# Two-layer sequence model: gated recurrence with causal attention, then state-space mixing

A Trainium2 kernel in Tile, and a series of changes to it. Each change is traced through the code, then its result is given.

The first layer runs convolution gates and a compressed-key attention, the second a chunked state-space scan, and each layer ends in an output product and a layer norm. Most matrix products use float32r high and low parts in three TensorE passes, `pv` in two, into eight one-bank `ps` tiles. Python code emits every instruction in order, and `later` with `tick` defers steps by a number of units, so that score banks, exponentials, transposes and the `pv` products of different groups interleave. In `phase_attn` the 32 entries of `GROUPS` are taken in turn; `ready` holds key blocks that can be transposed, and `flow` holds up to `LAG` transposed blocks before `pv` uses them. The framework places the waits from the order in which the code writes and reads each tile, including the DRAM tiles such as `D["y0"]`, so a read must stand after its write in the emitted code.

## The inputs

The reference program's inputs, by name, type and shape:

~~~text
x: float32 [1, 2048, 1024]
positions: int32 [1, 2048]
ab_w_in: float32 [1, 1024, 1952]
ab_conv_w: float32 [1, 4, 512]
ab_conv_b: float32 [1, 512]
ab_gate_a_w: float32 [1, 8, 64, 64]
ab_gate_a_b: float32 [1, 512]
ab_gate_x_w: float32 [1, 8, 64, 64]
ab_gate_x_b: float32 [1, 512]
ab_lambda: float32 [1, 512]
mla_q_norm: float32 [1, 256]
mla_kv_norm: float32 [1, 128]
mla_w_uq: float32 [1, 256, 768]
mla_w_ukv: float32 [1, 128, 1024]
ab_w_out: float32 [1, 1024, 1024]
ab_ln_g: float32 [1, 1024]
ab_ln_b: float32 [1, 1024]
ssd_w_in: float32 [1, 1024, 5152]
ssd_conv_w: float32 [1, 4, 3072]
ssd_conv_b: float32 [1, 3072]
ssd_dt_bias: float32 [1, 32]
ssd_a_log: float32 [1, 32]
ssd_d: float32 [1, 32]
ssd_norm: float32 [1, 2048]
ssd_w_out: float32 [1, 2048, 1024]
ssd_ln_g: float32 [1, 1024]
ssd_ln_b: float32 [1, 1024]
~~~

## The kernel

This version passes the check below. Parts that the changes do not touch are left out, as marked.

~~~python
import math
from contextlib import ExitStack
import concourse.bass as bass
import concourse.tile as tile
from concourse import mybir
F32 = mybir.dt.float32
F32R = mybir.dt.float32r
I32 = mybir.dt.int32
AF = mybir.ActivationFunctionType
ALU = mybir.AluOpType
AX = mybir.AxisListType
P = 128
SEQ = 2048
DM = 1024
CH = 512
NCH = SEQ // CH
KB = DM // P
NT = SEQ // P
ALPHA = (2.0 * 2) ** 0.25
NEG = -2.0 ** 100
SCALE = 96 ** -0.5
C_ID, C_TRI, C_ONE = 0, 128, 256
C_FREQ, C_PH, C_TURN = 384, 416, 448
NCST = 480
V_CW, V_CB, V_BA, V_BX, V_LAM, V_QN, V_KN = 0, 16, 20, 24, 28, 32, 34
NV0 = 35
GROUPS = [(pr, c, e) for pr in range(4) for c in ((3, 1, 0, 2) if pr == 3 else (3, 2, 1, 0)) for e in range(2)]
EL, TL, LAG, SLACK = 3, 1, 5, 4
GL, GT, RT = 3, 3, 5
DONE, AT, ST, LA = 3, 1, 2, 2
VB = 2
SP, F1, F2 = 4, 6, 3
VISITS = ([(t, (0,)) for t in range(F1 + F2)] + [(t, (1,)) for t in range(F1 + F2)]
          + [(t, (0, 1)) for t in range(F1 + F2, NT)])
XS = (2, 3, 6, 7, 8, 9, 4, 5, 0, 1)
class K:
    def __init__(self, tc, A, out, dbg=None):
        self.tc, self.nc, self.A, self.out, self.dbg = tc, tc.nc, A, out, dbg or {}
        self.defer = []
        self.unit = 0
    def later(self, lag, fn):
        self.defer.append((self.unit + lag, fn))
    def tick(self):
        self.unit += 1
        while True:
            due = [d for d in self.defer if d[0] <= self.unit]
            if not due:
                return
            d = due[0]
            self.defer.remove(d)
            d[1]()
    def flush(self):
        while self.defer:
            self.tick()
# ... lines 55 to 61 left out
    def load_at(self, at, slot, src, lag=3, eng=None, rows=None):
        nc, box = self.nc, []
        eng = eng or (nc.vector, nc.gpsimd)
        def read():
            st = self.stp.tile([P, 1024], F32, tag="st", name="st")
            nc.sync.dma_start(out=st, in_=src)
            box.append(st)
        def split():
            dst = self.W[:, slot] if isinstance(slot, int) else slot
            hi, lo = dst[:, 0:1024], dst[:, 1024:2048]
            if rows is not None:
                for k in range(2):
                    h, w = slice(512 * k, 512 * k + 512), rows[:, k:k + 1]
                    nc.scalar.activation(out=hi[:, h], in_=box[0][:, h], func=AF.Copy, scale=w)
                    nc.vector.scalar_tensor_tensor(out=lo[:, h], in0=box[0][:, h], scalar=w, in1=hi[:, h].bitcast(F32),
                                                   op0=ALU.mult, op1=ALU.subtract)
                return
            if eng[0] is nc.vector:
                nc.scalar.copy(hi, box[0])
            else:
                nc.gpsimd.tensor_scalar(out=hi, in0=box[0], scalar1=1.0, scalar2=0.0, op0=ALU.mult, op1=ALU.add)
            for k in range(2):
                h = slice(512 * k, 512 * k + 512)
                self.lo(eng[k], lo[:, h], box[0][:, h], hi[:, h])
        self.later(at + lag, split)
        if at:
            self.later(at, read)
        else:
            read()
    def psum(self):
        return self.pp.tile([P, 512], F32, tag="ps", name="ps")
    def lo(self, eng, out, src, hi):
        eng.tensor_tensor(out=out, in0=src, in1=hi.bitcast(F32), op=ALU.subtract)
    def mm3(self, ps, terms):
        n = len(terms)
        for i, ((ah, al), (bh, bl)) in enumerate(terms):
            if i and i % 4 == 0:
                self.tick()
            self.nc.tensor.matmul(ps, ah, bh, start=(i == 0), stop=False)
            self.nc.tensor.matmul(ps, ah, bl, start=False, stop=False)
            self.nc.tensor.matmul(ps, al, bh, start=False, stop=(i == n - 1))
    def load_w(self, slot, src):
        nc = self.nc
        st = self.stp.tile([P, 1024], F32, tag="st", name="st")
# ... lines 106 to 113 left out
    def run(self):
        nc, tc, A = self.nc, self.tc, self.A
        with ExitStack() as ctx:
            dp = ctx.enter_context(tc.tile_pool(name="dram", bufs=1, space=bass.MemoryType.DRAM))
            core = ctx.enter_context(tc.tile_pool(name="core", bufs=1))
            ctx.enter_context(tc.manual_schedule())
            self.W = core.tile([P, 10, 2048], F32R, name="W")
            self.core = core
            self.stp = ctx.enter_context(tc.tile_pool(name="stp", bufs=2))
            self.ring = core.tile([P, 10, 1024], F32R, name="ring")
            self.cst = core.tile([P, NCST], F32, name="cst")
            self.im = core.tile([P, 2, 128], F32R, name="im")
            self.half = core.tile([P, 2], F32, name="half")
            nc.vector.memset(self.half[:, 0:1], -0.5)
            nc.vector.memset(self.half[:, 1:2], 0.5)
            self.ident = self.cst[:, C_ID:C_ID + 128]
            D = self.D = {}
            D["y0"] = dp.tile([NT, P, KB, P], F32, name="d_y0")
            D["sg"] = dp.tile([4, P, SEQ], F32, name="d_sg")
            D["kr"] = dp.tile([NCH, P, 2, 512], F32R, name="d_kr")
            D["q"] = dp.tile([8, NCH, P, 512], F32, name="d_q")
            D["k"] = dp.tile([4, NCH, P, 2, 512], F32R, name="d_k")
            D["x1"] = dp.tile([SEQ, DM], F32, name="d_x1")
            D["x1T"] = dp.tile([NCH, P, KB, 2, 512], F32R, name="d_x1T")
            D["li"] = dp.tile([len(GROUPS), 512], F32, name="d_li")
            D["cs"] = dp.tile([NT, 32, P], F32, name="d_cs")
            D["tab"] = dp.tile([NCH, 4, P, 4, 5, 8], F32, name="d_tab")
            D["y1"] = dp.tile([NT, P, 16, P], F32, name="d_y1")
            self.pp = ctx.enter_context(tc.tile_pool(name="ps", bufs=8, space=bass.MemoryType.PSUM))
            self.layer0()
            with ExitStack() as c2:
                self.l1c = c2.enter_context(tc.tile_pool(name="l1c", bufs=1))
                self.xst = self.l1c.tile([P, 2, 512], F32, name="xst")
                self.o0 = ExitStack()
                self.phase_out0(self.o0.enter_context(tc.tile_pool(name="o0", bufs=2)))
# ... lines 149 to 163 left out
    def xdma(self, c, kp):
        if kp in (0, 2) or self.xall:
            st = self.xsp.tile([P, 2, 512], F32, tag="xs", name="xs", bufs=1 + self.xall)
        else:
            st = self.stp.tile([P, 2, 512], F32, tag="st", name="st")
# ... lines 169 to 176 left out
    def xk(self, c, kb):
        return self.ktile(self.xbase + c * KB + kb)
    def wblk(self, slot, kb):
        w = self.W[:, slot, :]
        return w[:, kb * 128:kb * 128 + 128], w[:, 1024 + kb * 128:1024 + kb * 128 + 128]
    def layer0(self):
        nc, tc, A = self.nc, self.tc, self.A
        self.xbase = 0
        self.nring = 14
        with ExitStack() as c1:
            self.xall = True
            self.xsp = c1.enter_context(tc.tile_pool(name="xsp1", bufs=1))
            self.a1 = c1.enter_context(tc.tile_pool(name="a1", bufs=1))
            self.phase_a1()
            self.a2_begin()
            self.flush()
        with ExitStack() as c2:
            self.ctp = c2.enter_context(tc.tile_pool(name="ctp", bufs=1))
            with ExitStack() as c3:
                self.xall = False
                self.xsp = c3.enter_context(tc.tile_pool(name="xsp2", bufs=1))
                self.a2 = c3.enter_context(tc.tile_pool(name="a2", bufs=2))
                self.phase_a2()
                self.qkv_begin()
                self.flush()
            with ExitStack() as c3:
                self.a3 = c3.enter_context(tc.tile_pool(name="a3", bufs=3))
                self.phase_qkv()
                self.flush()
        with ExitStack() as c2:
            self.at = c2.enter_context(tc.tile_pool(name="at", bufs=1))
            self.prp = lambda: c2.enter_context(tc.tile_pool(name="pr", bufs=2))
            self.phase_attn()
            self.flush()
# ... lines 211 to 223 left out
    def phase_a1(self):
        nc, A, p, v = self.nc, self.A, self.a1, self.nc.vector
        wab = p.tile([P, 4, 2, 2, 128], F32R, name="wab")
        gst = [p.tile([P, 2, 512], F32, tag="aa", name="aa", bufs=2)[:, 0] for _ in range(2)]
        for st in gst:
            nc.gpsimd.memset(st, 0.0)
        ws = self.stp.tile([P, 1024], F32, tag="st", name="st")
        xs = [p.tile([P, 2, 512], F32, tag=k, name=k, bufs=2) for k in ("xc", "r", "ig", "hh")]
# ... lines 232 to 242 left out
        v0 = self.v0 = self.core.tile([P, NV0], F32, name="v0")
# ... lines 244 to 248 left out
        pos = p.tile([P, NT], I32, name="pos")
        nc.sync.dma_start(out=pos, in_=A["pos"])
        nc.sync.dma_start(out=self.cst, in_=A["cst"])
        ns = p.tile([P, 128], F32, name="ns")
        nc.sync.dma_start(out=ns, in_=A["neg"])
        self.posf = self.core.tile([P, NT], F32, name="posf")
        z = p.tile([P, 7, 4], F32, name="z")
# ... lines 256 to 270 left out
        def mask():
            nc.scalar.copy(self.im[:, 0], self.ident)
            nc.scalar.copy(self.im[:, 1], ns)
        self.later(RT, mask)
        halo = p.tile([P, 4, 3], F32, name="halo")
        v.memset(halo, 0.0)
        carry = p.tile([P, 4], F32, name="carry")
        v.memset(carry, 0.0)
        def pair(c, q):
            T = {}
            def alloc():
                for k in ("xc", "sg", "r", "ig", "aa", "hh"):
                    T[k] = p.tile([P, 2, 512], F32, tag=k, name=k, bufs=2)
            def conv(j, ps):
# ... lines 285 to 295 left out
                def split():
                    hl = p.tile([P, 2, 512], F32R, tag="hl", name="hl", bufs=2)
# ... lines 298 to 338 left out
            def tail4():
                sg = T["sg"]
                for j in range(2):
                    nc.sync.dma_start(out=self.D["y0"][4 * c:4 * c + 4, :, 2 * q + j, :].rearrange("t p n -> p t n"),
                                      in_=sg[:, j].rearrange("p (t n) -> p t n", n=P))
            def unit(j, gate):
                u = q * 4 + gate * 2 + j
                if c == 0 and u < 6:
# ... lines 347 to 362 left out
    def load_wc(self, s, at=1):
        nc = self.nc
        box = []
        def read():
            st = self.stp.tile([P, 2, 416], F32, tag="st", name="st")
            nc.sync.dma_start(out=st, in_=self.A["wC"][:, 2 * s:2 * s + 2, :])
            box.append(st)
        def split():
            w = self.W[:, (4, 5, 8, 9)[s], 0:1664].rearrange("p (h k n) -> p h k n", h=2, k=2)
            nc.scalar.copy(w[:, 0], box[0])
# ... lines 373 to 376 left out
    def wc(self, kb):
        w = self.W[:, (4, 5, 8, 9)[kb // 2], 0:1664].rearrange("p (h k n) -> p h k n", h=2, k=2)
        return w[:, 0, kb % 2], w[:, 1, kb % 2]
# ... lines 380 to 383 left out
    def a2_gate_post(self, b, c, ps):
        sg = self.a2.tile([P, 512], F32, tag="sg", name="sg", bufs=2)
# ... lines 386 to 400 left out
    def phase_a2(self):
# ... lines 402 to 404 left out
        self.cT = [self.ctp.tile([P, 2, 3, 512], F32R, name=f"cT{c}") for c in range(NCH)]
        self.wkv = self.ctp.tile([P, 2, 1024], F32R, name="wkv")
        self.rope = self.ctp.tile([P, NT, 64], F32, name="rope")
        def table():
            posf = self.posf
            row = lambda i: self.cst[:, i:i + 32].rearrange("p (o n) -> p o n", o=1).to_broadcast([P, NT, 32])
            ang = p.tile([P, 512], F32, tag="cn", name="cn", bufs=4).rearrange("p (t n) -> p t n", n=32)
            k = p.tile([P, 512], F32, tag="cn", name="cn", bufs=4).rearrange("p (t n) -> p t n", n=32)
# ... lines 413 to 423 left out
        def sines(ang):
# ... lines 425 to 428 left out
            nc.gpsimd.tensor_scalar(out=rope[:, :, 32:48], in0=rope[:, :, 48:64], scalar1=-1.0, scalar2=0.0, op0=ALU.mult, op1=ALU.add)
        def gate(b, c):
            ps = self.a2_gate(b, c)
            self.later(1, lambda: self.a2_gate_post(b, c, ps))
        def ctile(c, t):
# ... lines 434 to 439 left out
            def post():
                s = p.tile([P, 4], F32, tag="ss", name="ss", bufs=4)
                cn = p.tile([P, 512], F32, tag="cn", name="cn", bufs=4)
# ... lines 443 to 446 left out
                nc.gpsimd.tensor_tensor(out=s[:, 0:2], in0=s[:, 2:4], in1=self.half[:, 0:1].to_broadcast([P, 2]), op=ALU.pow)
                def norm():
                    nc.scalar.activation(out=cn[:, 0:256], in_=ps[:, 0:256], func=AF.Copy, scale=s[:, 0:1])
                    nc.scalar.activation(out=cn[:, 256:384], in_=ps[:, 256:384], func=AF.Copy, scale=s[:, 1:2])
                    nc.scalar.copy(cn[:, 384:416], ps[:, 384:416])
                def turn():
                    kk = p.tile([P, 2, 32], F32, tag="kk", name="kk")
                    r, x = self.rope[:, 4 * c + t], cn[:, 384:416]
                    v.tensor_tensor(out=kk[:, 0], in0=x, in1=r[:, 0:32], op=ALU.mult)
                    v.tensor_tensor(out=kk[:, 1, 0:16], in0=x[:, 16:32], in1=r[:, 32:48], op=ALU.mult)
                    v.tensor_tensor(out=kk[:, 1, 16:32], in0=x[:, 0:16], in1=r[:, 48:64], op=ALU.mult)
                    v.tensor_tensor(out=cn[:, 384:512].rearrange("p (a b) -> p a b", a=4),
                                    in0=kk[:, 0:1].to_broadcast([P, 4, 32]), in1=kk[:, 1:2].to_broadcast([P, 4, 32]), op=ALU.add)
# ... lines 460 to 483 left out
    def load_scaled(self, dst_hi, dst_lo, src, g, lag):
        nc = self.nc
        st = self.stp.tile([P, 1024], F32, tag="st", name="st")
        nc.sync.dma_start(out=st, in_=src)
        def split():
            nc.gpsimd.tensor_scalar(out=st, in0=st, scalar1=g, scalar2=0.0, op0=ALU.mult, op1=ALU.add)
            nc.scalar.copy(dst_hi, st)
            self.lo(nc.gpsimd, dst_lo, st, dst_hi)
        self.later(lag, split)
    def stage(self):
        self.cnt += 1
        return self.ring[:, self.cnt % 10, :].rearrange("p (s n) -> p s n", s=2)
    def qkv_begin(self):
# ... lines 497 to 500 left out
        def vunit(tt):
# ... lines 502 to 512 left out
            self.later(1, post)
        def kunit(pr, c):
            ps = self.psum()
            self.mm3(ps, [((self.wkv[:, 0, pr * 128:pr * 128 + 128], self.wkv[:, 1, pr * 128:pr * 128 + 128]),
# ... lines 517 to 534 left out
    def phase_qkv(self):
        nc, p = self.nc, self.a3
        cT, D = self.cT, self.D
        T = {}
        def factors(c):
# ... lines 540 to 542 left out
            t = T[c] = p.tile([P, 512], F32, tag=f"T{c}", name=f"T{c}", bufs=1)
            for e in range(2):
                nc.scalar.activation(out=t[64 * e:64 * e + 64], in_=pt[0:64], func=AF.Copy, scale=SCALE)
        def qunit(h, c):
# ... lines 547 to 549 left out
            def post():
                qf = p.tile([P, 512], F32, tag="qf", name="qf", bufs=4)
# ... lines 552 to 559 left out
        for n, (pr, c, e) in enumerate(GROUPS):
# ... lines 561 to 569 left out
            if n == 16:
                self.split_q(0)
    def load_k(self, pr, kc, e):
        r = slice(64 * e, 64 * e + 64)
        self.nc.sync.dma_start(out=self.ring[r, 4 * e + kc, :].bitcast(F32),
                               in_=self.D["k"][pr, kc, r].bitcast(F32).rearrange("p s n -> p (s n)"))
# ... lines 576 to 581 left out
    def load_q(self, n):
        pr, c, e = GROUPS[n]
        self.qst[n] = self.stp.tile([P, 512], F32, tag="st", name="st")
# ... lines 585 to 589 left out
    def phase_attn(self):
        nc, A, p, v = self.nc, self.A, self.at, self.nc.vector
        vv = self.W[:, 0:8, :].rearrange("p h (k n) -> p h k n", n=128)
        ring, D = self.ring, self.D
        N = len(GROUPS)
        im = self.im
        ptx = p.tile([P, 2, 1024], F32R, name="ptx")
        g, li, y = (p.tile([P, 512], F32, name=k) for k in ("g", "li", "y"))
        half = lambda e: slice(64 * e, 64 * e + 64)
        mx = [p.tile([P, 12], F32, name=f"mx{i}") for i in range(6)]
        sms = [p.tile([P, 8], F32, name=f"ls{i}") for i in range(4)]
        prp = self.prp()
        prob, sums, accs = {}, {}, {}
        ready, flow = [], []
        def scores(n, i):
            pr, c, e = GROUPS[n]
            q = ring[:, 8 + n % 2, :]
            qh, ql = q[:, i * 128:i * 128 + 128], q[:, 512 + i * 128:512 + i * 128 + 128]
            m, banks = mx[(4 * n + i) % 6], {}
            nm = m[:, 4:5] if c else m[:, 0:1]
            if i == 0:
                sums[n] = sms[n % 4]
            ls = sums[n]
            def bank(kc):
                nw = 512 if kc < c else 128 * (i + 1)
                ps = self.psum()
                k = ring[:, 4 * e + kc, :]
                nc.tensor.matmul(ps[:, 0:nw], qh, k[:, 0:nw], start=True, stop=False)
                nc.tensor.matmul(ps[:, 0:nw], qh, k[:, 512:512 + nw], start=False, stop=False)
                nc.tensor.matmul(ps[:, 0:nw], ql, k[:, 0:nw], start=False, stop=kc < c)
                if kc == c:
                    nc.tensor.matmul(ps[:, nw - 128:nw], im[:, 0], im[:, 1], start=False, stop=True)
                v.tensor_reduce(out=m[:, kc:kc + 1], in_=ps[:, 0:nw], axis=AX.X, op=ALU.max, negate=True)
                banks[kc] = ps, nw
                if kc == 0:
                    if c:
                        v.tensor_reduce(out=nm, in_=m[:, 0:c + 1], axis=AX.X, op=ALU.min)
                    for b in range(c + 1):
                        self.later(b + EL, lambda b=b: expo(c - b))
            def expo(b):
                if n not in prob:
                    while ready and ready[0][0] < n - 1:
                        trans()
                    prob[n] = prp.tile([P, 7424], F32, tag="pr", name="pr")
                ps, nw = banks[b]
                o = 512 * c * i + 64 * i * (i + 1) + 512 * b
                acc = m[:, 6 + b:7 + b] if c else ls[:, i:i + 1]
                nc.scalar.activation(out=prob[n][:, o:o + nw], in_=ps[:, 0:nw], func=AF.Exp, bias=nm, accum_out=acc)
                if b == 0:
                    if i == 3:
                        ready.extend((n, kb) for kb in range(4 * c + 4))
                    self.later(1, total)
            def total():
                if c:
                    v.tensor_reduce(out=ls[:, i:i + 1], in_=m[:, 6:7 + c], axis=AX.X, op=ALU.add)
                if i == 3:
                    v.reciprocal(out=ls[:, 4:8], in_=ls[:, 0:4])
                    sums.pop(n)
                    self.later(1, lambda: nc.sync.dma_start(out=D["li"][n].rearrange("(i p) -> p i", p=P), in_=ls[:, 4:8]))
            return [lambda kc=kc: bank(kc) for kc in range(c, -1, -1)]
        def trans():
            n, kb = ready.pop(0)
            pr, c, e = GROUPS[n]
            i0 = max(0, kb - 4 * c)
            ps = self.psum()
            for i in range(i0, 4):
                o = 512 * c * i + 64 * i * (i + 1) + kb * 128
                nc.tensor.transpose(ps[:, i * 128:i * 128 + 128], prob[n][:, o:o + 128], self.ident)
            self.cnt += 1
            k = self.cnt % 6
            hl = self.W[:, 8 + k // 2, k % 2 * 1024:k % 2 * 1024 + 1024] if k < 4 else ptx[:, k - 4]
            hl = hl.rearrange("p (s n) -> p s n", s=2)
            w = slice(128 * i0, 512)
            self.later(TL, lambda: nc.scalar.copy(hl[:, 0, w], ps[:, w]))
            self.later(TL + 1, lambda: self.lo(v, hl[:, 1, w], ps[:, w], hl[:, 0, w]))
            flow.append((n, kb, hl, w))
            if kb == 4 * c + 3:
                prob[n] = None
            if len(flow) > LAG:
                pv()
            self.tick()
        def pv():
            n, kb, hl, w = flow.pop(0)
            pr, c, e = GROUPS[n]
            nkb = 4 * c + 4
            if kb == 0:
                accs[n] = self.psum()
            if kb == nkb - 2:
                nc.sync.dma_start(out=li[half(e)], in_=D["li"][n].partition_broadcast(64))
                nc.sync.dma_start(out=g[half(e)], in_=D["sg"][pr, half(e), c * 512:c * 512 + 512])
            acc = accs[n]
            for s in range(2):
                nc.tensor.matmul(acc[:, w], vv[:, 2 * pr + e, kb], hl[:, s, w],
                                 start=(kb == 0 and s == 0), stop=(kb == nkb - 1 and s == 1))
            if kb == nkb - 1:
                r, o = half(e), half(1 - e)
                def copy():
                    nc.scalar.copy(y[r], acc[o])
                    nc.gpsimd.tensor_tensor(out=g[r], in0=g[r], in1=li[r], op=ALU.mult)
                def add():
                    v.tensor_tensor(out=y[r], in0=y[r], in1=acc[r], op=ALU.add)
                    accs.pop(n)
                def fin():
                    nc.gpsimd.tensor_tensor(out=y[r], in0=y[r], in1=g[r], op=ALU.mult)
                def store():
                    nc.sync.dma_start(out=D["y0"][4 * c:4 * c + 4, r, 4 + pr, :].rearrange("t p n -> p t n"),
                                      in_=y[r].rearrange("p (t n) -> p t n", n=P))
                self.later(1, copy)
                self.later(2, add)
                self.later(3, fin)
                self.later(5, store)
        for n in range(N):
            pr, c, e = GROUPS[n]
            su = [b for i in range(4) for b in scores(n, i)]
            for i, s in enumerate(su):
                s()
                self.tick()
                if i == 1 and n + 1 < N:
                    self.split_q(n + 1)
                if i == 2 and n + 2 < N:
                    self.load_q(n + 2)
                for _ in range(-(-len(ready) // (len(su) - i + SLACK))):
                    trans()
            if pr < 3:
                self.load_k(pr + 1, c, e)
            k = n - (N - 9)
            if 0 <= k < 6:
                self.load_at(0, k, A["wo0"][k], 7, (nc.gpsimd, nc.gpsimd))
        k, old, ws = 0, True, []
        def last_w(i):
            nc.scalar.copy(self.W[:, 6 + i, 0:1024], ws[i])
            self.lo(v, self.W[:, 6 + i, 1024:2048], ws[i], self.W[:, 6 + i, 0:1024])
        def read_w():
            for i in range(2):
                ws.append(self.stp.tile([P, 1024], F32, tag="st", name="st"))
                nc.sync.dma_start(out=ws[i], in_=A["wo0"][6 + i])
        todo = [(0, read_w), (1, lambda: [self.out0_load(tt) for tt in range(4)]),
                (6, lambda: self.out0_split(0)), (8, lambda: self.out0_split(1))]
        while ready or flow or any(d[1].__qualname__.endswith("expo") for d in self.defer):
            while todo and todo[0][0] <= k:
                todo.pop(0)[1]()
            if old and k > 3 and not any(x[0] < N - 1 for x in ready + flow):
                old = False
                self.later(2, lambda: last_w(0))
            k += 1
            if ready:
                trans()
            else:
                if flow:
                    pv()
                self.tick()
        for _, fn in todo:
            fn()
        if old:
            last_w(0)
        last_w(1)
        ps = self.out0_ps = [self.psum(), self.psum()]
        for hf in range(2):
            self.out0_mm(ps[hf], 0, hf, 0, 4)
            self.tick()
        for hf in range(2):
            self.out0_mm(ps[hf], 0, hf, 4, 8)
            self.tick()
    def out0_load(self, tt):
        self.nc.sync.dma_start(out=self.ring[:, 6 + tt % 4, :].bitcast(F32),
                               in_=self.D["y0"][tt].rearrange("p k n -> p (k n)"))
    def out0_split(self, tt):
        nc, r = self.nc, 2 * (tt % 3)
        src = self.ring[:, 6 + tt % 4, :].bitcast(F32)
        nc.scalar.copy(self.ring[:, r, :], src)
        for k, eng in enumerate((nc.vector, nc.gpsimd)):
            h = slice(512 * k, 512 * k + 512)
            self.lo(eng, self.ring[:, r + 1, h], src[:, h], self.ring[:, r, h])
# ... lines 763 to 770 left out
    def phase_out0(self, p):
        nc, A, D = self.nc, self.A, self.D
        gb = p.tile([P, 2, DM], F32, name="gb", bufs=1)
        nc.sync.dma_start(out=gb, in_=A["ln0"].partition_broadcast(P))
        xs = {}
        def load_x(tt):
            x = p.tile([P, DM], F32, tag="x", name="x", bufs=4)
            nc.sync.dma_start(out=x, in_=A["x"][tt * P:tt * P + P, :])
            xs[tt] = x, p.tile([P, 20], F32, tag="bn", name="bn", bufs=4)
        def unit(tt, half):
# ... lines 781 to 792 left out
            self.later(2, post)
            def scale(x, s):
                self.layernorm(x, s, gb)
                nc.sync.dma_start(out=D["x1"][tt * P:tt * P + P, :], in_=x)
                self.later(4, lambda: turn(x))
            def turn(x):
                c, t = divmod(tt, 4)
                st = []
                for hf in range(2):
                    pt = self.psum()
                    for j in range(4):
                        kb = 4 * hf + j
                        nc.tensor.transpose(pt[:, j * 128:j * 128 + 128], x[:, kb * 128:kb * 128 + 128], self.ident)
                    p3 = pt.rearrange("p (j n) -> p j n", n=128)
                    o = p.tile([P, 4, 2, P], F32R, tag="xt", name="xt", bufs=3)
                    f = self.xst[:, hf].rearrange("p (j n) -> p j n", j=4)
                    nc.scalar.copy(f, p3)
                    nc.scalar.copy(o[:, :, 0], p3)
                    self.lo(nc.gpsimd, o[:, :, 1], f, o[:, :, 0])
                    st.append(o)
                    nc.sync.dma_start(out=D["x1T"][c, :, 4 * hf:4 * hf + 4, :, t * 128:t * 128 + 128].bitcast(F32), in_=o.bitcast(F32))
                self.later(2, lambda: self.dt_tile(p, tt, st))
# ... lines 815 to 832 left out
    def dt_setup(self, p):
        nc, A = self.nc, self.A
        self.wdt = p.tile([P, KB, 64], F32R, name="wdt", bufs=1)
        st = self.stp.tile([P, KB, 32], F32, tag="st", name="st")
# ... lines 837 to 839 left out
        self.dtv = p.tile([P, 2, 32], F32, name="dtv", bufs=1)
        nc.sync.dma_start(out=self.dtv, in_=A["dtv"].partition_broadcast(P))
        nc.scalar.activation(out=self.dtv[:, 1], in_=self.dtv[:, 1], func=AF.Exp)
    def dt_tile(self, p, tt, xt):
# ... lines 844 to 850 left out
        if t == 0:
            self.dtr = p.tile([P, 4, 32], F32, tag="dr", name="dr")
        dr, d = self.dtr, p.tile([64, P], F32, tag="dq", name="dq")
        def post():
            nc.scalar.copy(d, ps[0:64, 0:128])
            self.later(2, turn)
        def turn():
            pt = self.psum()
            nc.tensor.transpose(pt[:, 0:64], d, self.ident[0:64, 0:64])
            def add():
                o = dr[:, t]
                nc.vector.tensor_tensor(out=o, in0=pt[:, 0:32], in1=self.dtv[:, 0], op=ALU.add)
                nc.vector.tensor_tensor(out=o, in0=o, in1=pt[:, 32:64], op=ALU.add)
                if t == 3:
                    self.dt_chunk(p, c, dr)
            self.later(1, add)
        self.later(1, post)
    def dt_chunk(self, p, c, dr):
        nc, D = self.nc, self.D
        z = p.tile([P, 5, 128], F32, tag="dz", name="dz", bufs=1)
        self.softplus(z, dr.rearrange("p t h -> p (t h)"))
        tab = p.tile([P, 4, 4, 5, 8], F32, tag="dtab", name="dtab", bufs=1)
# ... lines 873 to 891 left out
        def turn():
            pt = self.psum()
            for t in range(4):
                nc.tensor.transpose(pt[0:32, t * 128:t * 128 + 128], cs[:, t * 32:t * 32 + 32], self.ident)
            ct = p.tile([32, 512], F32, tag="dct", name="dct", bufs=1)
            nc.scalar.copy(ct, pt[0:32])
            nc.sync.dma_start(out=D["cs"][4 * c:4 * c + 4].rearrange("t h n -> h t n"),
                              in_=ct.rearrange("h (t n) -> h t n", t=4))
            nc.sync.dma_start(out=D["tab"][c].rearrange("g p t k h -> p g (t k h)"),
                              in_=tab.rearrange("p g t k h -> p g (t k h)"))
        self.later(4, sums)
        self.later(6, turn)
    def wslot(self, s):
        return s if s < 4 else (8, 9, 4, 5, 6, 7)[s - 4]
    def ssd_weights(self):
        A = self.A
        for s, at in ((6, 1), (7, 1), (8, 4), (9, 5), (0, 7), (1, 8), (2, 10), (3, 11)):
            self.load_at(at, self.wslot(s), A["w1"][0, s])
    def xslot(self, n, kb):
        return self.ring[:, XS[(KB * n + kb) % 10], :]
# ... lines 912 to 915 left out
    def phase_ssd(self, ctx):
# ... lines 917 to 919 left out
        vec = pc.tile([P, 24, 5], F32, name="vec1")
        nc.sync.dma_start(out=vec, in_=A["vec1"])
        halo = pc.tile([P, 6, 3], F32, name="halo1")
        p = h = dsk = None
        blk = lambda g, s: (g * 4 + s - 6) if s >= 6 else (16 + g if s == 4 else 20 + g)
        N = 4 * NCH
        xslot, load_xk = self.xslot, self.load_xk
        zw = lambda kb, s: self.W[:, kb // 2, s * 1024 + (kb % 2) * 512:s * 1024 + (kb % 2) * 512 + 512]
        G, S = {}, {}
        def table(n):
            g, c = divmod(n, NCH)
            t = S[n]["tab"] = p.tile([P, 4, 5, 8], F32, tag="tab", name="tab", bufs=2)
# ... lines 932 to 952 left out
        def post(n, s, ps):
            g, c = divmod(n, NCH)
            st = S[n]
            if s < 4:
                z = st["z", s] = p.tile([P, 512], F32, tag="z", name="z", bufs=6)
                nc.scalar.activation(out=z, in_=ps, func=AF.Silu)
            elif s >= 6:
                o = st["x", s - 6] = pc.tile([P, 512], F32, tag="xT", name="xT", bufs=7)
                conv(g, s - 6, ps, o)
            else:
                nm = "BC"[s - 4]
                o = st[nm] = pc.tile([P, 512], F32, tag=nm, name=nm, bufs=2)
                conv(g, s, ps, o)
        def pair(n, ss, mid=None, free=None):
            us = [(s, self.psum(), list(terms(n, s))) for s in ss]
            def block(ps, tm, k):
# ... lines 969 to 972 left out
            def done(s, ps):
                self.later(5 if n == 0 and s < 2 else 2, lambda: post(n, s, ps))
# ... lines 975 to 994 left out
        def bc(ap):
            return ap.rearrange("p (h n) -> p h n", h=8)
        hb = lambda a: a.rearrange("p (h o) -> p h o", o=1).to_broadcast([P, 8, 64])
        def step(n, j, t0):
# ... lines 999 to 1002 left out
            R = {}
            def prep():
# ... lines 1005 to 1007 left out
                e = p.tile([P, 8, 128], F32, tag="e", name="e", bufs=2)
                nc.sync.dma_start(out=e, in_=D["cs"][tt, 8 * g:8 * g + 8].partition_broadcast(P))
                R["e"] = e
            def expo():
                dt, cs, ecs, dd, cd = R["t"]
                e = R["e"]
                for hd in range(8):
                    nc.scalar.activation(out=e[:, hd], in_=e[:, hd], func=AF.Relu, scale=-1.0, bias=cs[:, hd:hd + 1])
                nc.scalar.activation(out=e, in_=e, func=AF.Exp, scale=-1.0)
            def turn():
                st = S[n]
                px = R["px"] = self.psum()
                for u in range(4):
                    nc.tensor.transpose(px[:, u * 128:u * 128 + 128], st["x", u][:, tok], self.ident)
                pb = R["pb"] = self.psum()
                nc.tensor.transpose(pb[:, 0:128], st["B"][:, tok], self.ident)
                nc.tensor.matmul(pb[:, 128:256], st["B"][:, tok], st["C"][:, tok], start=True, stop=True)
            def spread():
                dt, cs, ecs, dd, cd = R["t"]
                px, pb = R["px"], R["pb"]
                xs = R["xs"] = p.tile([P, 512], F32, tag="xs", name="xs")
                if not last:
                    t1 = R["t1"] = p.tile([P, 512], F32, tag="t1", name="t1")
                    v.tensor_tensor(out=bc(t1), in0=bc(px), in1=hb(dd), op=ALU.mult)
                bh = R["bh"] = p.tile([P, 2, 128], F32R, tag="bh", name="bh")
                nc.scalar.copy(bh[:, 0], pb[:, 0:128])
                cbm = p.tile([P, 128], F32, tag="cbm", name="cbm")
                v.tensor_tensor(out=cbm, in0=pb[:, 128:256], in1=cst[:, C_TRI:C_TRI + 128], op=ALU.mult)
                self.lo(v, bh[:, 1], pb[:, 0:128], bh[:, 0])
                xf = R["xf"] = p.tile([P, 512], F32, tag="xf", name="xf")
# ... lines 1038 to 1040 left out
                if not first:
                    ch = R["ch"] = p.tile([P, 2, 128], F32R, tag="ch", name="ch")
# ... lines 1043 to 1045 left out
            def split():
                if not last:
                    xd = R["xd"] = p.tile([P, 2, 512], F32R, tag="xd", name="xd")
                    nc.scalar.copy(xd[:, 0], R["t1"])
                    self.lo(v, xd[:, 1], R["t1"], xd[:, 0])
                    if not first:
                        nc.gpsimd.tensor_tensor(out=bc(h), in0=bc(h), in1=hb(R["t"][4]), op=ALU.mult)
            def products():
                ch, xf = R.get("ch"), R["xf"]
                py = R["py"] = self.psum()
                for k in range(8):
                    o, e = slice(k * 64, k * 64 + 64), R["e"][:, k]
                    for r in (slice(0, 64), slice(64, 128)):
                        nc.tensor.matmul(py[r, o], e[:, r], xf[:, o], start=True, stop=True)
                if not first:
                    hl = G["hl"]
                    po = R["po"] = self.psum()
                    self.mm3(po, [((ch[:, 0], ch[:, 1]), (hl[:, 0], hl[:, 1]))])
            def products2():
                bh, xd = R["bh"], R.get("xd")
                if not last:
                    pst = R["pst"] = self.psum()
                    self.mm3(pst, [((bh[:, 0], bh[:, 1]), (xd[:, 0], xd[:, 1]))])
            def out():
                y = R["y"] = p.tile([P, 512], F32, tag="y", name="y", bufs=2)
                if first:
                    v.tensor_tensor(out=y, in0=R["xs"], in1=R["py"], op=ALU.add)
                else:
                    v.tensor_tensor(out=bc(y), in0=bc(R["po"]), in1=hb(R["t"][2]), op=ALU.mult)
                    v.tensor_tensor(out=y, in0=y, in1=R["py"], op=ALU.add)
                    nc.gpsimd.tensor_tensor(out=y, in0=y, in1=R["xs"], op=ALU.add)
                nc.gpsimd.tensor_tensor(out=y, in0=y, in1=S[n]["z", j], op=ALU.mult)
            def state():
                if first:
                    v.tensor_copy(h, R["pst"])
                elif not last:
                    v.tensor_tensor(out=h, in0=h, in1=R["pst"], op=ALU.add)
                if not last:
                    hl = G["hl"] = p.tile([P, 2, 512], F32R, tag="hl", name="hl")
                    nc.scalar.copy(hl[:, 0], h)
                    self.lo(v, hl[:, 1], h, hl[:, 0])
            def norm():
                y = R["y"]
                q = R["q"] = p.tile([P, 4], F32, tag="q", name="q", bufs=2)
                j2 = R["e"][:, 0:4].rearrange("p k n -> p (k n)")
                nc.scalar.activation(out=j2, in_=y, func=AF.Square, accum_out=q[:, 0:1])
                nc.gpsimd.tensor_scalar(out=q[:, 1:2], in0=q[:, 0:1], scalar1=1.0 / 512, scalar2=1e-6, op0=ALU.mult, op1=ALU.add)
                nc.gpsimd.tensor_tensor(out=q[:, 2:3], in0=q[:, 1:2], in1=self.half[:, 0:1], op=ALU.pow)
            def scale():
                nc.scalar.activation(out=R["y"], in_=R["y"], func=AF.Copy, scale=R["q"][:, 2:3])
            def back():
                y = R["y"]
                pt = R["pt"] = self.psum()
                for u in range(4):
                    nc.tensor.transpose(pt[:, u * 128:u * 128 + 128], y[:, u * 128:u * 128 + 128], self.ident)
            def store():
                o = R["o"] = p.tile([P, 512], F32, tag="yo", name="yo", bufs=2)
                nc.scalar.copy(o, R["pt"])
            def write():
                o = R["o"]
                nc.sync.dma_start(out=D["y1"][tt, :, 4 * g:4 * g + 4].rearrange("p k n -> p (k n)"), in_=o)
            for at, fn in ((-4, prep), (-1, expo), (0, turn), (0, spread), (2, split), (4, products), (4, out), (5, products2), (5, state),
                           (6, norm), (8, scale), (10, back), (10, store), (12, write)):
                self.later(t0 + at, fn)
        def open_l1():
            nonlocal p, h, dsk
            self.flush_of("phase_out0", "dt_")
            self.o0.close()
            p = ctx.enter_context(self.tc.tile_pool(name="l1", bufs=1))
            dsk = p.tile([P, 32], F32, name="dsk")
            nc.sync.dma_start(out=dsk, in_=A["dsk"].partition_broadcast(P))
            h = p.tile([P, 512], F32, name="h")
# ... lines 1118 to 1152 left out
    def out1_weights(self):
        self.o1w = {}
        self.nw = self.core.tile([P, 16], F32, name="nw")
        self.nc.sync.dma_start(out=self.nw, in_=self.A["nw"])
        for k, (sl, at) in enumerate(((4, 5), (5, 8), (6, 9), (0, 12), (1, 13), (2, 15), (3, 16), (8, 18), (9, 19), (7, 21))):
            self.o1w[k] = self.W[:, sl]
            self.load_at(at, sl, self.A["wo1"][k], rows=self.nw[:, 2 * (k % 8):2 * (k % 8) + 2])
    def out1_y(self, i):
        if i < len(VISITS):
            self.nc.sync.dma_start(out=self.ring[:, 0:2].bitcast(F32).rearrange("p a n -> p (a n)"),
                                   in_=self.D["y1"][VISITS[i][0]].rearrange("p k n -> p (k n)"))
    def out1_slots(self, i, q):
        return [self.ring[:, XS[4 * (i % 2) + 2 * k + q]] for k in range(2)]
    def out1_split(self, i):
        nc = self.nc
        for q in range(2):
            src, (hi, lo) = self.ring[:, q].bitcast(F32), self.out1_slots(i, q)
            nc.scalar.copy(hi, src)
            self.lo(nc.gpsimd if q else nc.vector, lo, src, hi)
    def out1_mm(self, i, half):
        ps = self.psum()
        if half == VISITS[i][1][0] and i + 1 < len(VISITS):
            self.out1_split(i + 1)
            self.out1_y(i + 2)
# ... lines 1177 to 1188 left out
    def out1_left(self, i, pool, tag, bufs):
        nc, tt = self.nc, VISITS[i][0]
        rows = self.D["x1"][tt * P:tt * P + P, 0:512]
        x = pool.tile([P, 512], F32, tag=tag, name=tag, bufs=bufs)
# ... lines 1193 to 1198 left out
    def out1_first(self):
        for i in range(F1):
            self.out1_left(i, self.stp, "st", 2)
    def phase_out1(self):
        nc, A, D = self.nc, self.A, self.D
        with ExitStack() as c1:
            p = c1.enter_context(self.tc.tile_pool(name="o1", bufs=2))
            w2 = p.tile([P, 6, 2048], F32R, name="w2", bufs=1)
            xs = {}
            def load_x(tt):
                x = p.tile([P, DM], F32, tag="x", name="x", bufs=3)
                nc.sync.dma_start(out=x, in_=D["x1"][tt * P:tt * P + P, :])
                xs[tt] = x, p.tile([P, 20], F32, tag="bn", name="bn", bufs=3)
# ... lines 1212 to 1214 left out
            gb = p.tile([P, 2, DM], F32, name="gb1", bufs=1)
            nc.sync.dma_start(out=gb, in_=A["ln1"].partition_broadcast(P))
            def post(tt, half, ps, only):
# ... lines 1218 to 1221 left out
                if half:
                    self.later(1, lambda: scale(tt, x, s))
            def scale(tt, x, s):
                if tt < NT - 1:
                    self.layernorm(x, s, gb)
                    nc.sync.dma_start(out=self.out[tt * P:tt * P + P, :], in_=x)
                    return
                for h in (slice(512, 1024), slice(0, 512)):
                    self.layernorm(x, s, gb, h, nc.vector if h.start == 0 else nc.gpsimd)
                    nc.sync.dma_start(out=self.out[tt * P:tt * P + P, h], in_=x[:, h])
# ... lines 1232 to 1248 left out
    def statistics(self, x, s, half):
        nc = self.nc
        nc.vector.bn_stats(out=s[:, 6 * half:6 * half + 6], in_=x[:, half * 512:half * 512 + 512])
        if half:
            nc.vector.bn_aggr(out=s[:, 12:14], in_=s[:, 0:12])
            nc.gpsimd.tensor_scalar(out=s[:, 14:15], in0=s[:, 13:14], scalar1=1.0, scalar2=1e-5, op0=ALU.mult, op1=ALU.add)
            nc.gpsimd.tensor_tensor(out=s[:, 15:16], in0=s[:, 14:15], in1=self.half[:, 0:1], op=ALU.pow)
    def layernorm(self, x, s, gb, h=slice(0, DM), eng=None):
        nc, x = self.nc, x[:, h]
        nc.vector.tensor_scalar(out=x, in0=x, scalar1=s[:, 12:13], scalar2=s[:, 15:16], op0=ALU.subtract, op1=ALU.mult)
# ... lines 1259 to 1281 left out
def constants():
    import numpy as np
    cst = np.zeros((P, NCST), np.float32)
    i = np.arange(P)
    cst[i, C_ID + i] = 1.0
    cst[:, C_TRI:C_TRI + P] = (i[:, None] <= i[None, :])
    cst[:, C_ONE:C_ONE + P] = 1.0
    inv = (np.float32(10000.0) ** (-np.arange(0, 32, 2, dtype=np.float32) / np.float32(32))).astype(np.float32)
    ph = np.repeat(np.array([math.pi / 2, 0.0], np.float32), 16)
    cst[:, C_FREQ:C_FREQ + 32] = np.tile(inv, 2)
    cst[:, C_PH:C_PH + 32] = ph
    cst[:, C_TURN:C_TURN + 32] = ph / (2 * math.pi)
    neg = np.where(i[None, :] > i[:, None], np.float32(NEG), np.float32(0.0))
    return cst, neg
def arrange(inp):
# ... lines 1297 to 1318 left out
    o["wkv"] = c(np.concatenate([kv[..., :64].reshape(P, 512), kv[..., 64:].reshape(P, 512)], axis=1))
    o["wo0"] = c(g["ab_w_out"][0].reshape(KB, P, DM))
    o["ln0"] = c(np.stack([g["ab_ln_g"][0], g["ab_ln_b"][0]]))
    w = g["ssd_w_in"][0]
    blk = w[:, 2048:5120].reshape(KB, P, 24, P).transpose(2, 1, 0, 3).reshape(24, P, 1024)
    z = w[:, :2048].reshape(4, 2, P, 4, 512).transpose(3, 0, 2, 1, 4).reshape(4, 4, P, 1024)
    o["w1"] = c(np.stack([np.concatenate([z[q], blk[16 + q:17 + q], blk[20 + q:21 + q], blk[4 * q:4 * q + 4]])
                          for q in range(4)]))
    o["wdt"] = c(w[:, 5120:].reshape(KB, P, 32).transpose(1, 0, 2))
    cw = np.concatenate([g["ssd_conv_w"][0], g["ssd_conv_b"]], axis=0)
    o["vec1"] = c(cw.reshape(5, 24, P).transpose(2, 1, 0))
    o["dtv"] = c(np.stack([g["ssd_dt_bias"][0], g["ssd_a_log"][0]]))
    o["dsk"] = c(g["ssd_d"][0])
    o["nw"] = c(g["ssd_norm"][0].reshape(16, P).T)
    o["wo1"] = c(g["ssd_w_out"][0].reshape(8, 2, P, 2, 512).transpose(3, 0, 2, 1, 4).reshape(16, P, DM))
    o["ln1"] = c(np.stack([g["ssd_ln_g"][0], g["ssd_ln_b"][0]]))
    o["cst"], o["neg"] = constants()
    return o
def kernel(**inputs):
# ... lines 1338 to 1344 left out
    for name, a in arrange(inputs).items():
        arrays[f"in_{name}_dram"] = a
        args[name] = nc.dram_tensor(f"in_{name}_dram", a.shape, _mybir.dt.from_np(a.dtype), kind="ExternalInput").ap()
    out = nc.dram_tensor("out_0_dram", (SEQ, DM), F32, kind="ExternalOutput").ap()
# ... lines 1349 to 1353 left out
~~~

## The check

Each version is built for the chip and then run in the instruction-level simulator with its race detector on. The run must end, and the outputs must be finite and agree with the reference within bounds. A version can fail by a data race (a PSUM bank conflict among them), a semaphore race, a deadlock, NaN or inf, wrong values, a read of memory that it has not written, or a refusal by the build. The simulator fills memory that was never written with NaN and refuses most reads of bytes that still belong to an earlier tile. Tile gives a tile its slot at its first write; tiles of one tag take their slots in the order in which the code first writes them, while other ready work may be reordered; a deadlock over slots is found when the kernel is built.

## Change 1, to the kernel above

~~~diff
--- before.py
+++ after.py
@@ -691,13 +691,11 @@
                     accs.pop(n)
                 def fin():
                     nc.gpsimd.tensor_tensor(out=y[r], in0=y[r], in1=g[r], op=ALU.mult)
-                def store():
                     nc.sync.dma_start(out=D["y0"][4 * c:4 * c + 4, r, 4 + pr, :].rearrange("t p n -> p t n"),
                                       in_=y[r].rearrange("p (t n) -> p t n", n=P))
                 self.later(1, copy)
                 self.later(2, add)
                 self.later(3, fin)
-                self.later(5, store)
         for n in range(N):
             pr, c, e = GROUPS[n]
             su = [b for i in range(4) for b in scores(n, i)]
~~~

The change moves the DMA that writes `y[r]` to `D["y0"]` from a separate `store` step at lag 5 into `fin` at lag 3. Two things are to be checked: whether the DMA still waits for the gpsimd multiply into `y[r]` that now stands just before it, and whether its earlier place in the sync queue holds back no load that the multiply depends on.

`fin` multiplies `y[r]` by `g[r]` on gpsimd, and its next statement reads `y[r]` in `nc.sync.dma_start`. Both touch the same tile, so the DMA gets a wait on the multiply's completion; the Trainium skill's page "DMA: Bandwidth & Descriptors" says that such a wait is made on the issuing sequencer before dispatch. `add` has run at lag 2 and `fin` runs at lag 3, so the stored bytes are the finished product.

A waiting DMA holds what stands behind it in the sync queue. The multiply needs `copy`, `add`, the product of `g[r]` and `li[r]`, and the loads `out=li[half(e)]` and `out=g[half(e)]`. Those loads are issued at `kb == nkb - 2`, one block before `kb == nkb - 1` schedules `fin`, so they stand ahead of the store. Loads behind it, such as `self.load_q(n + 2)`, feed later groups or the output product, not this multiply. No circle forms, and the next `copy` into `y[r]` is ordered after the store's read.

Verdict: it passes the check.

Result: the version passed the check.

## Change 2, on top of change 1

~~~diff
--- before.py
+++ after.py
@@ -24,7 +24,7 @@
 NCST = 480
 V_CW, V_CB, V_BA, V_BX, V_LAM, V_QN, V_KN = 0, 16, 20, 24, 28, 32, 34
 NV0 = 35
-GROUPS = [(pr, c, e) for pr in range(4) for c in ((3, 1, 0, 2) if pr == 3 else (3, 2, 1, 0)) for e in range(2)]
+GROUPS = [(pr, c, e) for pr in range(4) for c in ((3, 0, 1, 2) if pr == 3 else (3, 2, 1, 0)) for e in range(2)]
 EL, TL, LAG, SLACK = 3, 1, 5, 4
 GL, GT, RT = 3, 3, 5
 DONE, AT, ST, LA = 3, 1, 2, 2
@@ -601,6 +601,7 @@
         prp = self.prp()
         prob, sums, accs = {}, {}, {}
         ready, flow = [], []
+        end = [lambda: None, lambda: None]
         def scores(n, i):
             pr, c, e = GROUPS[n]
             q = ring[:, 8 + n % 2, :]
@@ -674,7 +675,8 @@
             nkb = 4 * c + 4
             if kb == 0:
                 accs[n] = self.psum()
-            if kb == nkb - 2:
+            if kb == max(3, nkb - 8):
+                end[e]()
                 nc.sync.dma_start(out=li[half(e)], in_=D["li"][n].partition_broadcast(64))
                 nc.sync.dma_start(out=g[half(e)], in_=D["sg"][pr, half(e), c * 512:c * 512 + 512])
             acc = accs[n]
@@ -685,17 +687,25 @@
                 r, o = half(e), half(1 - e)
                 def copy():
                     nc.scalar.copy(y[r], acc[o])
+                def gate():
                     nc.gpsimd.tensor_tensor(out=g[r], in0=g[r], in1=li[r], op=ALU.mult)
                 def add():
                     v.tensor_tensor(out=y[r], in0=y[r], in1=acc[r], op=ALU.add)
                     accs.pop(n)
                 def fin():
                     nc.gpsimd.tensor_tensor(out=y[r], in0=y[r], in1=g[r], op=ALU.mult)
+                def store():
                     nc.sync.dma_start(out=D["y0"][4 * c:4 * c + 4, r, 4 + pr, :].rearrange("t p n -> p t n"),
                                       in_=y[r].rearrange("p (t n) -> p t n", n=P))
                 self.later(1, copy)
                 self.later(2, add)
-                self.later(3, fin)
+                left = [gate, fin, store]
+                def upto(k):
+                    while len(left) > k:
+                        left.pop(0)()
+                end[e] = lambda: upto(0)
+                for at, k in ((4, 2), (6, 1), (10, 0)) if c else ((8, 2), (10, 1), (14, 0)):
+                    self.later(at, lambda k=k: upto(k))
         for n in range(N):
             pr, c, e = GROUPS[n]
             su = [b for i in range(4) for b in scores(n, i)]
~~~

The change reorders the last pair's groups, loads `li` and `g` at an earlier block except where `c` is 0, and spreads `gate`, `fin` and `store` over later units, with `end[e]()` to run what is left. Two things are to be checked: whether `end[e]()` issues every outstanding use of `li`, `g` and `y` in that half before they are rewritten, and whether the `D["li"][n]` write precedes its earlier read.

At a group's last block `pv` sets `left = [gate, fin, store]`, and the timed calls of `upto(k)` with 2, 1 and 0 pop them in order, each once. Up to the next `end[e]()` of that half lie at least four blocks of the other half and blocks 0 to 2 of its own, with a tick after every `pv`. `copy` at lag 1 and `add` at lag 2 are therefore over. `end[e]()` issues what remains before the two loads rewrite `li` and `g`, and `y[r]` is next written by that group's own `copy`.

`D["li"][n]` is written two units after `ready.extend`, one for `total` and one for its lambda. The read comes at block 3, 3, 4 or 8 for `c` from 0 to 3. Block 3 reaches `pv` only after `trans` has taken blocks 0 to 3, with four ticks, so the write stands first.

The `c == 0` groups 26 and 27 are closed by `end[e]()` at block 3 of groups 28 and 29, used no later than the transpose of block 0 of group 30, inside the loop and ahead of `out0_load`.

Verdict: it passes the check.

Result: the version passed the check.

## Change 3, on top of change 2

~~~diff
--- before.py
+++ after.py
@@ -24,7 +24,7 @@
 NCST = 480
 V_CW, V_CB, V_BA, V_BX, V_LAM, V_QN, V_KN = 0, 16, 20, 24, 28, 32, 34
 NV0 = 35
-GROUPS = [(pr, c, e) for pr in range(4) for c in ((3, 0, 1, 2) if pr == 3 else (3, 2, 1, 0)) for e in range(2)]
+GROUPS = [(pr, c, e) for pr in range(4) for c in ((3, 1, 0, 2) if pr == 3 else (3, 2, 1, 0)) for e in range(2)]
 EL, TL, LAG, SLACK = 3, 1, 5, 4
 GL, GT, RT = 3, 3, 5
 DONE, AT, ST, LA = 3, 1, 2, 2
@@ -626,7 +626,7 @@
                     if c:
                         v.tensor_reduce(out=nm, in_=m[:, 0:c + 1], axis=AX.X, op=ALU.min)
                     for b in range(c + 1):
-                        self.later(b + EL, lambda b=b: expo(c - b))
+                        self.later(b + EL, lambda b=b: expo(b))
             def expo(b):
                 if n not in prob:
                     while ready and ready[0][0] < n - 1:
@@ -636,7 +636,7 @@
                 o = 512 * c * i + 64 * i * (i + 1) + 512 * b
                 acc = m[:, 6 + b:7 + b] if c else ls[:, i:i + 1]
                 nc.scalar.activation(out=prob[n][:, o:o + nw], in_=ps[:, 0:nw], func=AF.Exp, bias=nm, accum_out=acc)
-                if b == 0:
+                if b == c:
                     if i == 3:
                         ready.extend((n, kb) for kb in range(4 * c + 4))
                     self.later(1, total)
@@ -675,7 +675,7 @@
             nkb = 4 * c + 4
             if kb == 0:
                 accs[n] = self.psum()
-            if kb == max(3, nkb - 8):
+            if kb == max(0, nkb - 8):
                 end[e]()
                 nc.sync.dma_start(out=li[half(e)], in_=D["li"][n].partition_broadcast(64))
                 nc.sync.dma_start(out=g[half(e)], in_=D["sg"][pr, half(e), c * 512:c * 512 + 512])
@@ -704,7 +704,7 @@
                     while len(left) > k:
                         left.pop(0)()
                 end[e] = lambda: upto(0)
-                for at, k in ((4, 2), (6, 1), (10, 0)) if c else ((8, 2), (10, 1), (14, 0)):
+                for at, k in ((4, 2), (6, 1), (10, 0)):
                     self.later(at, lambda k=k: upto(k))
         for n in range(N):
             pr, c, e = GROUPS[n]
~~~

The change restores the group order 3, 1, 0, 2, runs `expo` from bank 0 upward, loads `li` and `g` from block 0 in short groups, and uses one set of lags. Two things are to be checked: whether the eight `ps` slots suffice when the first-written score bank is read last, and whether the `c == 0` stores to `D["y0"]` are issued before `out0_load`.

A row with `c == 3` writes four `ps` tiles, bank 3 first, and its four exponentials run from three units after bank 0, each freeing one bank. Before the first of them the next row can write two more banks, which makes six. While the four exponentials run, a unit writes at most one bank or transpose tile and frees one bank, in either direction of `expo`. At other times a row's four banks and two further tiles are the most, since a transpose tile is done after `TL + 1`, two units. `accs` holds at most two tiles, because `add` pops a finished one at lag 2. Six and two are eight, and any freed slot serves.

Count units from group 30's last bank as 0. `ready` is empty there: the at most eight blocks of groups 28 and 29 went one per step. Group 30's blocks enter at unit 5, and steps 3 to 11 of group 31 take block j at 5 + 2j. With `LAG` 5, block 3 of group 29 (`c == 0`) is used at unit 13, so its store runs at 23; group 28's runs at 15. The tail's pass at `k` 0 ticks to 23, and `out0_load` follows at `k` 1. The earlier `end[e]()` at block 0 comes at least five `pv` calls, each with a tick, after the last block of that half, so `copy` and `add` stand before it.

Verdict: it passes the check.

Result: the version passed the check.

## Change 4, on top of change 2

~~~diff
--- before.py
+++ after.py
@@ -24,7 +24,7 @@
 NCST = 480
 V_CW, V_CB, V_BA, V_BX, V_LAM, V_QN, V_KN = 0, 16, 20, 24, 28, 32, 34
 NV0 = 35
-GROUPS = [(pr, c, e) for pr in range(4) for c in ((3, 0, 1, 2) if pr == 3 else (3, 2, 1, 0)) for e in range(2)]
+GROUPS = [(pr, c, e) for pr in range(4) for c in ((3, 1, 0, 2) if pr == 3 else (3, 2, 1, 0)) for e in range(2)]
 EL, TL, LAG, SLACK = 3, 1, 5, 4
 GL, GT, RT = 3, 3, 5
 DONE, AT, ST, LA = 3, 1, 2, 2
~~~

The change sets the last pair's group order to 3, 1, 0, 2 and keeps the spread lags of `gate`, `fin` and `store`. Two things are to be checked: whether `end[e]()` runs only after `copy` and `add` of the previous group in that half, and whether the `c == 0` stores, at lag 14 or at `end[e]()`, are issued before `out0_load` reads `D["y0"]`.

`end[1]()` for group 29 runs at its block 3. After group 27's last `pv` come group 28's four blocks and group 29's blocks 0 to 2, each with a tick, while `copy` and `add` have lags 1 and 2. The longer groups leave wider gaps, so `end[e]()` always finds both done.

For the stores, count units from group 30's last bank as 0. `ready` is empty there, since the blocks of groups 28 and 29 went one per step. Group 30's twelve blocks enter at unit 5, and steps 3 to 11 of group 31 take block j at 5 + 2j. With five blocks kept in `flow`, block 3 of group 28 is used at unit 5 and block 3 of group 29 at unit 13. Lag 14 puts their stores at 19 and 27.

The tail's pass at `k` 0 ticks to unit 23, and `out0_load` reads `D["y0"]` at `k` 1. `end[1]()` could come earlier only at block 4 of group 31, whose blocks enter at unit 25. The 64 rows of group 29's half are read before anything has written them, which is NaN.

Verdict: it produces NaN or inf.

Result: the version produced NaN or inf.

~~~text
NonfiniteError: d_y0_72 has 8192 nan elements, 6.25%
~~~

## Change 5, on top of change 2

~~~diff
--- before.py
+++ after.py
@@ -138,7 +138,7 @@
             D["li"] = dp.tile([len(GROUPS), 512], F32, name="d_li")
             D["cs"] = dp.tile([NT, 32, P], F32, name="d_cs")
             D["tab"] = dp.tile([NCH, 4, P, 4, 5, 8], F32, name="d_tab")
-            D["y1"] = dp.tile([NT, P, 16, P], F32, name="d_y1")
+            D["y1"] = dp.tile([NT, 32, 4, 16, P], F32, name="d_y1")
             self.pp = ctx.enter_context(tc.tile_pool(name="ps", bufs=8, space=bass.MemoryType.PSUM))
             self.layer0()
             with ExitStack() as c2:
@@ -1102,18 +1102,15 @@
             def scale():
                 nc.scalar.activation(out=R["y"], in_=R["y"], func=AF.Copy, scale=R["q"][:, 2:3])
             def back():
-                y = R["y"]
-                pt = R["pt"] = self.psum()
-                for u in range(4):
-                    nc.tensor.transpose(pt[:, u * 128:u * 128 + 128], y[:, u * 128:u * 128 + 128], self.ident)
-            def store():
                 o = R["o"] = p.tile([P, 512], F32, tag="yo", name="yo", bufs=2)
-                nc.scalar.copy(o, R["pt"])
+                v.transpose(out=o, in_=R["y"])
             def write():
                 o = R["o"]
-                nc.sync.dma_start(out=D["y1"][tt, :, 4 * g:4 * g + 4].rearrange("p k n -> p (k n)"), in_=o)
+                for b in range(4):
+                    r = slice(32 * b, 32 * b + 32)
+                    nc.sync.dma_start(out=D["y1"][tt, :, g, :, r], in_=o[r].rearrange("r (u s) -> r u s", s=32))
             for at, fn in ((-4, prep), (-1, expo), (0, turn), (0, spread), (2, split), (4, products), (4, out), (5, products2), (5, state),
-                           (6, norm), (8, scale), (10, back), (10, store), (12, write)):
+                           (6, norm), (8, scale), (10, back), (12, write)):
                 self.later(t0 + at, fn)
         def open_l1():
             nonlocal p, h, dsk
@@ -1167,8 +1164,9 @@
             self.load_at(at, sl, self.A["wo1"][k], rows=self.nw[:, 2 * (k % 8):2 * (k % 8) + 2])
     def out1_y(self, i):
         if i < len(VISITS):
-            self.nc.sync.dma_start(out=self.ring[:, 0:2].bitcast(F32).rearrange("p a n -> p (a n)"),
-                                   in_=self.D["y1"][VISITS[i][0]].rearrange("p k n -> p (k n)"))
+            for g in range(4):
+                self.nc.sync.dma_start(out=self.ring[:, g // 2, g % 2 * 512:g % 2 * 512 + 512].bitcast(F32),
+                                       in_=self.D["y1"][VISITS[i][0], :, g].rearrange("r (m k) n -> r m (k n)", m=4))
     def out1_slots(self, i, q):
         return [self.ring[:, XS[4 * (i % 2) + 2 * k + q]] for k in range(2)]
     def out1_split(self, i):
@@ -1337,8 +1335,9 @@
     o["vec1"] = c(cw.reshape(5, 24, P).transpose(2, 1, 0))
     o["dtv"] = c(np.stack([g["ssd_dt_bias"][0], g["ssd_a_log"][0]]))
     o["dsk"] = c(g["ssd_d"][0])
-    o["nw"] = c(g["ssd_norm"][0].reshape(16, P).T)
-    o["wo1"] = c(g["ssd_w_out"][0].reshape(8, 2, P, 2, 512).transpose(3, 0, 2, 1, 4).reshape(16, P, DM))
+    turn = lambda a: a.reshape(4, 4, 4, 32, -1).transpose(0, 2, 3, 1, 4).reshape(a.shape)
+    o["nw"] = c(turn(g["ssd_norm"][0]).reshape(16, P).T)
+    o["wo1"] = c(turn(g["ssd_w_out"][0]).reshape(8, 2, P, 2, 512).transpose(3, 0, 2, 1, 4).reshape(16, P, DM))
     o["ln1"] = c(np.stack([g["ssd_ln_g"][0], g["ssd_ln_b"][0]]))
     o["cst"], o["neg"] = constants()
     return o
~~~

The change replaces the TensorE transposes in `back` with one VectorE transpose, gives `D["y1"]` a new layout, and permutes `nw` and `wo1` to match. Two things are to be checked: whether the channel order that block transpose, `write` and `out1_y` produce equals the order `turn` gives the weights, and whether each `out1_y` DMA maps its `[32, 4, 512]` source onto the 128 partitions of `ring`.

The Trainium skill's page "VectorE: DVE Perf Modes" says that a VectorE transpose acts on 32×32 blocks. So row 32b + r, column 32u + s of `o` holds token 32b + s, channel 32u + r of `y`. `write` sends it to `D["y1"][tt, :, g, :, r]` at row r, block u and position 32b + s, which makes the last axis the token. With u = 4m + k the channel is 512g + 128m + 32k + r. `turn` splits that index into g, m, k, r, and `transpose(0, 2, 3, 1, 4)` moves it to row 512g + 128k + 4r + m.

Each `out1_y` DMA has source axes r, m and (k, token), and a destination of 128 partitions by 512. Both have 65,536 elements taken in order, so source row (r, m) lands on partition 4r + m, and block k at column 128k of group g's 512. This is the block 4g + k and partition 4r + m of `nw` and `wo1`. The uneven steps lie on the DRAM side; the `ring` side steps partitions in its first axis only. Four such DMAs fill both `ring` entries that `out1_split` reads.

Verdict: it passes the check.

Result: the version passed the check.

## Change 6, to the kernel above

~~~diff
--- before.py
+++ after.py
@@ -24,7 +24,7 @@
 NCST = 480
 V_CW, V_CB, V_BA, V_BX, V_LAM, V_QN, V_KN = 0, 16, 20, 24, 28, 32, 34
 NV0 = 35
-GROUPS = [(pr, c, e) for pr in range(4) for c in ((3, 1, 0, 2) if pr == 3 else (3, 2, 1, 0)) for e in range(2)]
+GROUPS = [(pr, c, e) for pr in range(4) for c in ((0, 1, 2, 3) if pr % 2 else (3, 2, 1, 0)) for e in range(2)]
 EL, TL, LAG, SLACK = 3, 1, 5, 4
 GL, GT, RT = 3, 3, 5
 DONE, AT, ST, LA = 3, 1, 2, 2
~~~

The change makes odd pairs, the last included, visit their chunks in ascending order, while even pairs stay descending. Two things are to be checked: whether `phase_qkv`, which also walks `GROUPS`, writes each `D["q"]` piece before `load_q` reads it, and whether no later group of a pair still needs the `ring` chunk that `load_k(pr + 1, c, e)` overwrites after each group.

`load_q` takes its triple from `GROUPS`, as `phase_qkv` does, and the list still holds each of the 32 triples once, with the first two unchanged. `layer0` calls `self.phase_qkv()` and `self.flush()` before `self.phase_attn()`, whose `self.load_q(n + 2)` reads come after all writes of `D["q"]`. That place holds.

After the banks of a group the loop calls `self.load_k(pr + 1, c, e)`, which overwrites `ring[r, 4 * e + kc, :]` for `kc` equal to `c`. A group with chunk `c` reads `ring[:, 4 * e + kc, :]` for every `kc` from `c` down to 0. In descending order chunk `c` has no later reader in its pair.

Pair 1 now ascends. After group (1, 0, e) entry 4e receives pair 2's keys; then group (1, 1, e) runs `bank(0)` on it with pair 1's query. Group (1, 2, e) meets chunks 0 and 1 of pair 2, and (1, 3, e) chunks 0 to 2. The matmuls wait for the loads, so nothing races and all is finite, but pair 1's attention from row 512 on is computed against foreign keys.

Verdict: it gives wrong values.

Result: the version gave wrong values.

~~~text
output 0 (1, 2048, 1024): relative error 6.650e-01 (under 2e-2 is asked for); farthest at (0, 1480, 338): -3.161362409591675 for 1.4145077466964722
~~~

## Change 7, to the kernel above

~~~diff
--- before.py
+++ after.py
@@ -24,7 +24,7 @@
 NCST = 480
 V_CW, V_CB, V_BA, V_BX, V_LAM, V_QN, V_KN = 0, 16, 20, 24, 28, 32, 34
 NV0 = 35
-GROUPS = [(pr, c, e) for pr in range(4) for c in ((3, 1, 0, 2) if pr == 3 else (3, 2, 1, 0)) for e in range(2)]
+GROUPS = [(pr, c, e) for pr in range(4) for c in (3, 2, 1, 0) for e in range(2)]
 EL, TL, LAG, SLACK = 3, 1, 5, 4
 GL, GT, RT = 3, 3, 5
 DONE, AT, ST, LA = 3, 1, 2, 2
~~~

The change gives the last pair the same descending chunk order as the other pairs, so that the `c == 0` groups come last. Two things are to be checked: whether the stores of those groups to `D["y0"]` are issued before `out0_load` reads tiles 0 to 3, and whether the tail's `while` loop stays alive until the last `expo` has filled `ready`.

Groups 30 and 31 are now (3, 0, 0) and (3, 0, 1), with four blocks each, and their stores fill block `4 + pr`, 7, of `D["y0"]` tiles 0 to 3. Inside the loop `pv` runs only from `trans`, when `flow` exceeds `LAG`, that is with six entries. Behind block 3 of group 30 come only the four blocks of group 31, so five entries are the most; its `pv` falls to the tail's `if flow:` branch.

`store` runs five units after that `pv`. `out0_load` for tiles 0 to 3 is in `todo` at 1, after a single pass and a single tick of the tail. Even a `pv` in the first pass leaves the store of group 30 four units behind the read, and group 31 comes later still. Both halves of block 7 are read before any write, so the DMA has no write to wait for and fetches NaN into `ring`.

The tail itself stays alive: five blocks are left in `flow`, one tick goes with each, and the last `expo`, three units after the last bank, needs only one more. The loss comes from the read alone.

Verdict: it produces NaN or inf.

Result: the version produced NaN or inf.

~~~text
NonfiniteError: d_y0_72 has 16384 nan elements, 12.5%
~~~
